# A change to a kernel

A Trainium2 kernel in Tile. Each change is traced through the code before it is run; then its result is given, and at the end why.

## The inputs

From the reference program:

~~~python
D_MODEL = 2048
BATCH = 1
SEQ = 256
DEPTH = 2
GRID_W = 64
CTX_LEN = 256
EPS = 1e-6
NA_HEADS = 16
NA_HEAD_DIM = 128
NA_WIDTH = NA_HEADS * NA_HEAD_DIM
NA_KH = 8
NA_KW = 16
SSD_HEAD_DIM = 64
SSD_WIDTH = D_MODEL
SSD_HEADS = SSD_WIDTH // SSD_HEAD_DIM
SSD_GROUPS = 8
SSD_HPG = SSD_HEADS // SSD_GROUPS
SSD_STATE = 128
SSD_CONV = 5
SSD_CHUNK = 128
SSD_XBC = SSD_WIDTH + 2 * SSD_GROUPS * SSD_STATE
SC_WIDTH = D_MODEL
SC_CONV = 3
MIX_WIDTH = NA_WIDTH + SSD_WIDTH
COL_Q = 0
COL_GATE_A = COL_Q + NA_WIDTH
COL_Z = COL_GATE_A + NA_WIDTH
COL_K = COL_Z + SSD_WIDTH
COL_V = COL_K + NA_WIDTH
COL_XBC = COL_V + NA_WIDTH
COL_DT = COL_XBC + SSD_XBC
EVEN_IN = COL_DT + 2 * SSD_HEADS
ODD_IN = 4 * SC_WIDTH
N_EVEN = (DEPTH + 1) // 2
N_ODD = DEPTH // 2
DEPTH_2 = 1
CHUNK = 64
Q_BLOCK = 128
HEAD_DIM = 128
D_MIX = D_MODEL
D_SB = D_MIX // 2
D_CH = D_MIX - D_SB
N_HEADS_SB = D_SB // HEAD_DIM
N_HEADS_CH = D_CH // HEAD_DIM
LEFT_CHUNKS = 8
BAND = LEFT_CHUNKS + 1
REL_CLIP = 256
def setup_inputs(seed=0):
    out = dict(first_inputs(seed))
    for name, value in second_inputs(seed + 1).items():
        if name != "x":
            out[name + "_2"] = value
    return out
def setup_inputs(seed=0):
    import zlib
    import numpy as np
    out = dict(_drawn_inputs(seed))
    spreads = {}
    factors = {'ctx': 2.874,
     'ssd_conv_b': 7.522,
     'ssd_d': 7.229,
     'ssd_norm_g': 4.451,
     'q_norm_g': 8.0,
     'k_norm_g': 8.0,
     'na_rpb': 8.0,
     'norm_g_2': 6.776,
     'q_norm_g_2': 8.0,
     'k_norm_g_2': 8.0,
     'rel_bias_2': 8.0}
    for name, (base, spread) in spreads.items():
        noise = np.random.default_rng([zlib.crc32(name.encode()), seed]).standard_normal(out[name].shape)
        drawn = base * np.exp(spread * noise) if base else spread * noise
        out[name] = jnp.asarray(drawn.astype(out[name].dtype))
    for name, factor in factors.items():
        out[name] = (out[name] * factor).astype(out[name].dtype)
    return out
~~~

## The kernel

This version passes the check below. Parts that the changes do not touch are left out, as marked.

~~~python
from collections import deque
from contextlib import ExitStack
from itertools import cycle
import concourse.bass as bass
import concourse.tile as tile
from concourse import mybir
from concourse._compat import with_exitstack
F32 = mybir.dt.float32
F32R = mybir.dt.float32r
ACTF = mybir.ActivationFunctionType
ALU = mybir.AluOpType
AXL = mybir.AxisListType
D = 2048
S = 256
KT = D // 128
EPS = 1e-6
NEG = -1e30
Q0, GA0, Z0, K0, V0, XBC0, DT0 = 0, 2048, 4096, 6144, 8192, 10240, 14336
# ... lines 19 to 51 left out
):
    nc = tc.nc
    w_in = w_in[0]
    cst = ctx.enter_context(tc.tile_pool(name="cst", bufs=1))
    wk = ctx.enter_context(tc.tile_pool(name="wk", bufs=1))
# ... lines 57 to 59 left out
    def acc():
        return psp.tile([128, 512], F32, tag="acc", bufs=ACC, name="acc")
    def aux():
        return psp.tile([128, 512], F32, tag="aux", bufs=AUX, name="aux")
    TAGS = {"w8": (8, 2), "y8": (8, 4), "q4": (4, 1), "g4": (4, 1), "pa": (2, 2),
            "a2": (2, 2), "b2": (2, 2), "c2": (2, 2), "d2": (2, 2), "p2": (2, 2), "ac": (2, 1),
            "t1": (1, 2), "u1": (1, 2), "x1": (2, 2), "jk": (0.5, 1)}
    def work(shape, tag, dtype=F32):
        return wk.tile(shape, dtype, tag=tag, bufs=TAGS[tag][1], name=tag)
    def tap(name, ap):
        if taps is not None and name in taps:
            nc.sync.dma_start(out=taps[name], in_=ap)
    def act(out, in_, func=ACTF.Identity, **kw):
        nc.scalar.activation(out=out, in_=in_, func=func, **kw)
    def tt(out, a, b, op, eng=None):
        (eng or nc.vector).tensor_tensor(out=out, in0=a, in1=b, op=op)
    def ts(out, a, s1, op0, s2=None, op1=None):
        if op1 is None:
            nc.vector.tensor_scalar(out=out, in0=a, scalar1=s1, scalar2=None, op0=op0)
        else:
            nc.vector.tensor_scalar(out=out, in0=a, scalar1=s1, scalar2=s2, op0=op0, op1=op1)
    def stt(out, a, s, b, op0, op1):
        nc.vector.scalar_tensor_tensor(out=out, in0=a, scalar=s, in1=b, op0=op0, op1=op1)
    def flat(t):
        return t.rearrange("p a b -> p (a b)")
    def mm(o, lhsT, rhs, start=True, stop=True):
        nc.tensor.matmul(out=o, lhsT=lhsT, rhs=rhs, start=start, stop=stop, skip_group_check=True)
    def tr(o, src, idn=None):
        nc.tensor.transpose(out=o, in_=src, identity=ident if idn is None else idn)
    ADD, SUB, MUL, MAX = ALU.add, ALU.subtract, ALU.mult, ALU.max
    ident = cst.tile([128, 128], F32, name="ident")
    ones = cst.tile([128, 128], F32, name="ones")
# ... lines 92 to 95 left out
    zer_one = cst.tile([128, 3], F32, name="zer_one")
    nc.gpsimd.memset(zer_one, 0.0)
    nc.gpsimd.memset(zer_one[:, 1:2], 1.0)
    def sel(name, keep, step, cm, op, fill, base=0):
        t = cst.tile([128, 128], F32, name=name)
        nc.gpsimd.memset(t, keep)
        nc.gpsimd.affine_select(out=t, in_=t, pattern=[[step, 128]], compare_op=op, fill=fill, base=base, channel_multiplier=cm)
        return t
    nc.gpsimd.affine_select(out=ident, in_=ident, pattern=[[-1, 128]], compare_op=ALU.not_equal, fill=1.0, base=0, channel_multiplier=1)
# ... lines 105 to 115 left out
        for i, nm in enumerate(names):
# ... lines 117 to 121 left out
    x8 = [work([128, D], "y8") for _ in range(4)]
    def vcol(name, k=0, n=1):
        b = col_of[name] + k
        return vecs[:, b:b + n]
    cond = cst.tile([128, KT, 2], F32, name="cond")
# ... lines 127 to 140 left out
        ps = aux()
# ... lines 142 to 149 left out
    def rstd_of(dst, ss, n, inv):
        v = wk.tile([128, 16], F32, tag="rs", bufs=4, name="rsv")
        ts(v[:, 0:n], ss, inv, MUL, EPS, ADD)
        tt(dst, v[:, 0:n], mhalf[:, 0:n], ALU.pow, nc.gpsimd)
    def load_raw(W, kt0, n, col0, ncol):
        raw = wk.tile([128, n, ncol], F32, tag="raw", bufs=4, name="raw")
        nc.sync.dma_start(out=raw, in_=W[kt0 * 128:(kt0 + n) * 128, col0:col0 + ncol].rearrange("(k p) c -> p k c", p=128))
        return raw
# ... lines 158 to 160 left out
        nc.scalar.copy(out=h, in_=raw)
        tt(l, raw, h.bitcast(F32), SUB)
        return h, l
    gqk = cst.tile([128, 1], F32, name="gqk")
# ... lines 165 to 172 left out
        for nm, n in (("conv_w", 160), ("conv_b", 32)):
            ts(vcol(nm, 0, n), vcol(nm, 0, n), 0.5, MUL)
    def token_norms():
        for j in range(4):
            src = (x if j < 2 else con)[0]
# ... lines 178 to 180 left out
        junk = work([128, D], "w8")
        for j in range(4):
            act(junk, x8[j], ACTF.Square, accum_out=ss0[:, j:j + 1])
            rstd_of(rs0[:, j:j + 1], ss0[:, j:j + 1], 1, 1.0 / D)
            ts(x8[j], x8[j], rs0[:, j:j + 1], MUL)
    class Tile_:
# ... lines 187 to 219 stand in the diff
            try:
                next(q[0])
                n -= 1
            except StopIteration:
                q.popleft()
    def drain(q):
        while q:
# ... lines 227 to 234 stand in the diff
            if i == ROWS_AT + 8:
                later_rows()
            if i + LOADS < len(items):
                items[i + LOADS].load()
            if 0 <= i + SPLITS < len(items):
                items[i + SPLITS].prep()
            if i < 0:
                continue
            it = items[i]
            if it.before:
                it.before()
            it.use()
            if it.after:
# ... lines 248 to 255 stand in the diff
            def use(w):
                wh, wl = w
                for j, p in enumerate(ps()):
                    for q, k in enumerate(grp):
                        ah, al = A(k)
                        st, sp = k == k_first, k == k_last
                        if kind == "N":
                            o, t0 = p
                            sl = slice(t0, t0 + 128)
# ... lines 265 to 267 left out
                        else:
                            o, b0, t0, t1 = p
                            sl = slice(j * 128, j * 128 + 128)
# ... lines 271 to 279 left out
    def once(make):
        got = []
        def get():
            if not got:
                got.append(make())
            return got[0]
        return get
    def nps(toks, ncol=512):
        return once(lambda: [(acc()[:, 0:ncol], 128 * k) for k in toks])
    def tps(nb):
        def make():
            tl = [acc() for _ in range(nb // 2)]
            return [(tl[b // 2][:, (b % 2) * 256:(b % 2) * 256 + 256], b % 2 == 0, 0, 256) for b in range(nb)]
        return once(make)
    def bps(nb):
        return once(lambda: [(acc(), True, 0, 512) for _ in range(nb)])
    def banks(ps):
        return [bass.AP(p[0].tensor, p[0].offset, [list(p[0].ap[0]), [1, 512]]) for p in ps()[::2]]
    ada = {}
    for nm in ("sh0", "sc0"):
        ada[nm] = cst.tile([128, KT, 2], F32, name=nm)
    for nm in ("sh1", "sc1"):
# ... lines 302 to 308 stand in the diff
    def modulated(ps, scale_col, shift_col):
        n = len(scale_col)
        h = work([128, n * 256], "c2")
        for j in range(n):
            sl = slice(j * 256, j * 256 + 256)
            if shift_col is None:
                act(h[:, sl], ps[:, sl], scale=scale_col[j])
# ... lines 316 to 375 stand in the diff
            def use(raw):
                if q == 0:
                    box["a"] = a = work([128, 512], "ac")
                    if gate:
                        nc.gpsimd.memset(a, 0.0)
                        nc.sync.dma_start(out=a[0:1], in_=ada_b[layer:layer + 1, 2 * D + blk * 512:2 * D + blk * 512 + 512])
                a = box["a"]
                for k2 in range(2):
                    k = q * 2 + k2
                    if k == 0 and not gate:
                        ts(a, raw[:, k2], cond[:, k, 0:1], MUL)
                    else:
                        stt(a, raw[:, k2], cond[:, k, 0:1], a, MUL, ADD)
                if q == 7:
                    (held if nm == "g0" and blk == 0 else urgent).append(close(blk, a))
            return use
# ... lines 392 to 410 left out
        out_ = []
        for i, it in enumerate(items):
# ... lines 413 to 420 left out
        nc.gpsimd.affine_select(out=m[:, 0:48], in_=m[:, 0:48], pattern=[[1, 48]], compare_op=ALU.is_ge, fill=NEG, base=8 - 63, channel_multiplier=1)
        nc.gpsimd.affine_select(out=m[:, 16:64], in_=m[:, 16:64], pattern=[[-1, 48]], compare_op=ALU.is_ge, fill=NEG, base=7 - 16 + 63, channel_multiplier=-1)
# ... lines 423 to 436 left out
    def y_pairs(hs):
        def get(p):
            if p not in hs:
                t = yT[p // 4][:, (p % 4) * 2:(p % 4) * 2 + 2, :]
                hs[p] = split(flat(t), [128, 512], "a", 16)
            return hs[p]
        def A(k):
            return tuple(t[:, (k % 2) * 256:(k % 2) * 256 + 256] for t in get(k // 2))
        A.get = get
        return A
    def reversed_blocks(ap, n):
        return bass.AP(ap.tensor, ap.offset + n - 1, [list(ap.ap[0]), [n, 256 // n], [-1, n]])
    def softmax_rows(sc, nm):
        rsum = wk.tile([128, 1], F32, tag="rsum", bufs=4, name="rsum")
        act(sc, sc, ACTF.Exp, bias=nm, accum_out=rsum)
# ... lines 452 to 454 left out
    def scored(parts):
        mx = -3.0e38
        for dst, ps, bias in parts:
            m = wk.tile([128, 1], F32, tag="mx", bufs=4, name="mx")
            nc.vector.tensor_tensor_reduce(out=dst, in0=ps, in1=bias, scale=1.0, scalar=mx, op0=ADD, op1=MAX, accum_out=m)
            mx = m
# ... lines 461 to 471 stand in the diff
        rstd_of(r4, ssq, 4, 1.0 / 128)
        d3 = dst.rearrange("p (h e) -> p h e", h=4)
        tt(d3, d3, r4.unsqueeze(2).to_broadcast([128, 4, 128]), MUL)
    def silu_T(dst, ps):
        act(dst, ps, ACTF.Tanh, scale=0.5)
        stt(dst, dst, 1.0, ps, ADD, MUL)
        ts(dst, dst, 0.5, MUL)
    def na_items(g):
        t = {}
        kp, vp, qp, gp = nps(range(4)), nps(range(4)), nps(range(2)), tps(4)
        def k_done():
            t["k"] = work([128, 4, 512], "w8")
            for j in range(4):
                head_normed(t["k"][:, j], kp()[j][0])
        def v_done():
            t["v"] = work([128, 4, 512], "y8")
            for j in range(4):
                act(t["v"][:, j], vp()[j][0], ACTF.Copy)
        def q_done():
            t["q"] = work([128, 2, 512], "q4")
            for j in range(2):
                head_normed(t["q"][:, j], qp()[j][0])
        def g_done():
            t["g"] = work([128, 4, 256], "g4")
            for b, bank in enumerate(banks(gp)):
                silu_T(flat(t["g"][:, 2 * b:2 * b + 2]), bank)
            na_heads(g, t)
        return [product("N", w_in, range(16), K0 + g * 512, 512, kp, A_h, 0, 15, after=k_done),
                product("N", w_in, range(16), V0 + g * 512, 512, vp, A_h, 0, 15, after=v_done),
                product("N", w_in, range(16), Q0 + g * 512, 512, qp, A_h, 0, 15, after=q_done),
                product("T", w_in, range(16), GA0 + g * 512, 512, gp, A_h, 0, 15, after=g_done)]
# ... lines 503 to 553 stand in the diff
        b = work([128, 384], "pa")
        b3 = b.rearrange("p (b c) -> p b c", b=6)
        for hf in range(2):
            src = bass.AP(rpb.tensor, h * 465 + (5 - hf) * 31 + 15 - 63, [[1, 64], [31, 6], [1, 64]])
            nc.sync.dma_start(out=b3[64 * hf:64 * hf + 64], in_=src)
        tt(b3, b3, nwin.unsqueeze(1).to_broadcast([128, 6, 64]), ADD, nc.gpsimd)
        ps = aux()
        for j in range(4):
            tr(ps[:, j * 128:j * 128 + 128], kn[:, j, hs])
        kT = work([128, 512], "b2")
        act(kT, ps, scale=gqk)
        ps = aux()
        for j in range(2):
            tr(ps[:, j * 128:j * 128 + 128], qn[:, j, hs])
        qT = work([128, 256], "t1")
        act(qT.rearrange("p (a b) -> p a b", b=64), reversed_blocks(ps[:, 0:256], 64), ACTF.Copy)
        yield
        sc, pT = [], []
        def scores(t):
            ps = aux()
            mm(ps, qT[:, t * 128:t * 128 + 128], kT)
            s = work([128, 512], "a2")
            o = 128 * (1 - t)
            nm = scored([(s[:, 0:256], ps[:, 0:256], b[:, o:o + 256]),
                         (s[:, 256:512], ps[:, 256:512], zer_one[:, 0:1].to_broadcast([128, 256]))])
            softmax_rows(s, nm)
            sc.append(s)
        def turned(t):
            ps = aux()
# ... lines 583 to 605 left out
        box = {}
        def use_of(i):
            def use(w):
                if i == 0:
                    box["ps"] = acc()
                ps = box["ps"]
                for q in range(8):
                    k = i * 8 + q
                    ah, al = A_h(k)
                    mm(ps, w[:, q], ah, k == 0, False)
                    mm(ps[0:64], w[:, q, 0:64], al, False, k == 15)
                if i == 1:
                    normal.append(ssd_dt(ps))
            return use
# ... lines 620 to 640 left out
        act(u, u, ACTF.Exp, scale=-1.0)
# ... lines 642 to 657 left out
        for _ in range(3):
# ... lines 659 to 665 left out
        ps = aux()
# ... lines 667 to 677 left out
        ps = aux()
# ... lines 679 to 687 left out
        ps = aux()
# ... lines 689 to 698 left out
        src = work([128, nseq, 256], "pa")
        act(src, ps.rearrange("p (s t) -> p s t", s=nseq), ACTF.Copy)
        u = work([128, nseq, 256], "a2")
        act(u, src, scale=vcol("conv_w", 64 + blk), bias=vcol("conv_b", blk))
# ... lines 703 to 709 left out
        ps = aux()
# ... lines 711 to 717 left out
    def ssd_items(sg_i):
# ... lines 719 to 738 left out
        def c_chain():
            for b in range(2):
                cT = work([128, 1, 256], "t1")
                conv_silu(cT, cp()[b][0], 24 + sg_i * 2 + b, 1)
                t["CT"].append(cT)
            yield
        def b_chain():
            late = None
            for b in range(2):
                bT, turn = conv_turned(bp()[b][0], 16 + sg_i * 2 + b, "b2", t["bN"][:, b])
                t["BT"].append(bT)
                if late:
                    late()
                late = turn
                yield
# ... lines 754 to 764 left out
    def ssd_scan(sg_i, gi, BT, BN, CT, xN, sz):
        g = sg_i * 2 + gi
        xs = xN[:, :, gi * 256:gi * 256 + 256]
        hd = lambda d: slice(d * 32 + g * 4, d * 32 + g * 4 + 4)
        r4 = lambda ap: ap.rearrange("p (r e) -> p r e", r=4)
# ... lines 770 to 775 left out
        def decays(q):
            E = []
# ... lines 778 to 788 left out
        E = decays(0)
# ... lines 790 to 792 left out
        ps = aux()
# ... lines 794 to 799 left out
        ps = aux()
# ... lines 801 to 805 left out
        for q in range(2):
# ... lines 807 to 833 left out
            if q == 0:
                E = decays(1)
            yield
            yield
            ps = aux()
            for b in range(2):
                tr(ps[:, b * 128:b * 128 + 128], y[:, b * 128:b * 128 + 128])
# ... lines 841 to 872 stand in the diff
        tot = cst.tile([128, 2], F32, name="tot" + name)
        r = cst.tile([128, 2], F32, name="r" + name)
        hs = []
        def prepare():
            nc.vector.reduce_sum(out=tot, in_=ss, axis=AXL.X)
            rstd_of(r, tot, 2, 1.0 / D)
            for b4 in range(4):
                xn = work([128, 2, 512], "w8")
                for j in range(2):
                    ts(xn[:, j], xs()[j][:, b4 * 512:b4 * 512 + 512], r[:, j:j + 1], MUL)
                for b2 in range(2):
                    ps = aux()
                    for b in range(2):
                        for j in range(2):
                            tr(ps[:, b * 256 + j * 128:b * 256 + j * 128 + 128], xn[:, j, (b2 * 2 + b) * 128:(b2 * 2 + b) * 128 + 128])
# ... lines 888 to 906 stand in the diff
    EVERY = (1, 1, 2, 2)
    items += mixed(v1, more, 1) + mixed(g1, more, 2)
    items += dt_items()
    for g in range(1, 4):
        grp = na_items(g)
        for it, every in zip(grp, EVERY):
            items += mixed(it, more, every)
    assert not more
    for s_i in range(4):
# ... lines 916 to 922 stand in the diff
        if not x1:
# ... lines 924 to 936 stand in the diff
    assert not more
    A1 = cst.tile([128, KT], F32, name="A1")
    prep1, h1 = next_h(lambda: x1, ss1, "1", lambda k: A1[:, k:k + 1], lambda k: ada["sh1"][:, k:k + 1])
    def start_sc():
# ... lines 941 to 947 left out
    for j in range(4):
# ... lines 949 to 971 left out
        def bg_done(bgp=bgp, t=t, j=j):
            for b, bank in enumerate(banks(bgp)):
                kt = j * 4 + b * 2
                dst = yT[kt // 8][:, kt % 8:kt % 8 + 2, :]
                tt(flat(dst), bank, flat(t["g"][:, 2 * b:2 * b + 2]), MUL)
        for off, p_, done in ((2048, cgp, cg_done), (4096, hvp, hv_done), (6144, ggp, gg_done), (0, bgp, bg_done)):
            new = product("T", sc_in[0], range(16), off + j * 512, 512, p_, h1, 0, 15, after=done)
            if j == 0 and off == 2048:
                new[0].before = start_sc
            items += mixed(new, more, 3)
# ... lines 982 to 994 stand in the diff
        for t in sec["cb"]:
            nc.gpsimd.memset(t[64:128, 64:128], NEG)
            nc.gpsimd.memset(t[64:128, 320:384], NEG)
        sec["neg"] = m = work([128, 384], "ac")
# ... lines 999 to 1004 stand in the diff
        qp, kp, vp, gp = nps(range(2)), nps(range(2)), nps(range(2)), tps(4)
# ... lines 1006 to 1022 stand in the diff
        return [product("N", w_in2[0], range(16), base, 512, qp, h2, 0, 15, after=q_done),
                product("N", w_in2[0], range(16), base + 1024, 512, kp, h2, 0, 15, after=k_done),
                product("N", w_in2[0], range(16), base + 2048, 512, vp, h2, 0, 15, after=v_done),
                product("T", w_in2[0], range(16), base + 3072, 512, gp, h2, 0, 15, after=g_done)]
    def ch_head(h, h4, qn, kn, vn, sg):
        hs = slice(h4 * 128, h4 * 128 + 128)
        b = sec["cb"][h % 2]
        R = lambda off, n, w: bass.AP(rel_rev.tensor, h * 320 + off, [[1, n], [1, w]])
# ... lines 1031 to 1034 left out
        ps = aux()
# ... lines 1036 to 1042 left out
        ps = aux()
# ... lines 1044 to 1049 left out
        ps = aux()
# ... lines 1051 to 1055 left out
        ps = aux()
# ... lines 1057 to 1061 left out
    def sb_items(hf):
        base = hf * 512
        t = {}
        qp, kp, vp, gp = tps(4), tps(4), nps(range(2)), tps(4)
        def qk_done(i, p_):
            def done():
# ... lines 1068 to 1082 stand in the diff
        return [product("T", w_in2[0], range(16), base, 512, qp, h2, 0, 15, after=qk_done(0, qp)),
                product("T", w_in2[0], range(16), base + 1024, 512, kp, h2, 0, 15, after=qk_done(1, kp)),
                product("N", w_in2[0], range(16), base + 2048, 512, vp, h2, 0, 15, after=v_done),
                product("T", w_in2[0], range(16), base + 3072, 512, gp, h2, 0, 15, after=g_done)]
    def sb_head(h, h4, qT, kT, vn, sg):
        hs = slice(h4 * 128, h4 * 128 + 128)
        ps = aux()
# ... lines 1090 to 1094 left out
        act(e, e, ACTF.Exp, scale=-1.0)
        act(e, e, ACTF.Ln, bias=1.0)
# ... lines 1097 to 1108 left out
        ps = aux()
        mm(ps[:, 0:256], vn[:, 0, hs], w[:, 0:256], True, False)
        mm(ps[:, 128:256], vn[:, 1, hs], w[:, 256:384], False, True)
        tt(y_tile(h), ps[:, 0:256], sg[:, h4], MUL)
        yield
    second = []
    for hf in range(2):
        second += [it for grp in ch_items(hf) for it in grp]
# ... lines 1117 to 1131 stand in the diff
    "ssd_dt_bias", "ssd_d", "ssd_norm_g", "q_norm_g", "k_norm_g", "na_rpb", "na_ssd_w_out", "sc_w_in",
    "sc_conv_w", "sc_w_out", "norm_g_2", "w_in_2", "q_norm_g_2", "k_norm_g_2", "rel_bias_2", "w_out_2",
]
_OUTS = [((1, 256, 2048), "float32")]
def kernel(**inputs):
# ... lines 1137 to 1143 left out
    for name in _INS:
        a = _np.asarray(inputs[name])
        if name == "rel_bias_2":
            a = a[:, :, ::-1]
        a = _np.ascontiguousarray(a)
        arrays[f"in_{name}_dram"] = a
        args.append(nc.dram_tensor(f"in_{name}_dram", a.shape, _mybir.dt.from_np(a.dtype), kind="ExternalInput").ap())
# ... lines 1151 to 1157 stand in the diff
    return got[0]
~~~

## The check

Each version is built for the chip and then run in the instruction-level simulator with its race detector on. The run must end, and the outputs must be finite and agree with the reference within bounds. A version can fail by a data race, a semaphore race, a deadlock, NaN or inf, wrong values, a read of memory that it has not written, or a refusal by the build. The simulator fills memory that was never written with NaN and refuses most reads of bytes that still belong to an earlier tile. Tile gives a tile its slot at its first write; tiles of one tag take their slots in the order in which the code first writes them, while other ready work may be reordered; a deadlock over slots is found when the kernel is built.

## Change 1, to the kernel above

~~~diff
--- before.py
+++ after.py
@@ -187,33 +187,54 @@
         def __init__(self, W, kt0, n, col0, ncol, use, split_=True, before=None, after=None, steps=1):
             self.src, self.use_, self.split_ = (W, kt0, n, col0, ncol), use, split_
             self.before, self.after, self.steps = before, after, steps
+        raw = None
         def load(self):
-            self.raw = load_raw(*self.src)
+            if self.raw is None:
+                self.raw = load_raw(*self.src)
         def prep(self):
             self.w = split(self.raw, list(self.raw.shape), "w", 3) if self.split_ else self.raw
         def use(self):
             self.use_(self.w)
             self.raw = self.w = None
-    class Pair(Tile_):
-        def __init__(self, tag, kt0, s, use):
-            super().__init__(ada_w[0], kt0, 2, s * 256, 256, use, split_=False)
+    class Quad(Tile_):
+        def __init__(self, tag, kt0, s, use, split_):
+            super().__init__(ada_w[0], kt0, 4, s * 128, 128, use, split_)
             self.tag = tag
         def load(self):
             W, kt0, n, col0, ncol = self.src
-            if self.tag in ("a2", "b2"):
-                self.raw = [work([128, 2, 256], self.tag) for _ in range(2)]
+            if TAGS.get(self.tag, (4, 1))[0] == 2:
+                self.raw = [work([128, 4, 128], self.tag) for _ in range(2)]
             else:
-                t = wk.tile([128, 2, 2, 256], F32, tag="raw", bufs=4, name="raw") if self.tag == "raw" else work([128, 2, 2, 256], self.tag)
+                t = wk.tile([128, 2, 4, 128], F32, tag="raw", bufs=4, name="raw") if self.tag == "raw" else work([128, 2, 4, 128], self.tag)
                 self.raw = [t[:, 0], t[:, 1]]
-            for i in range(2):
-                rows_ = W[(kt0 + i) * 128:(kt0 + i + 1) * 128, 0:2 * D].rearrange("p (w c) -> p w c", w=2)
-                nc.sync.dma_start(out=self.raw[i], in_=rows_[:, :, col0:col0 + ncol])
+            for w in range(2):
+                cols_ = W[kt0 * 128:(kt0 + 4) * 128, w * D + col0:w * D + col0 + ncol]
+                nc.sync.dma_start(out=self.raw[w], in_=cols_.rearrange("(k p) c -> p k c", p=128))
+        def prep(self):
+            if not self.split_:
+                self.w = self.raw
+                return
+            h, l = self.w = [wk.tile([128, 2, 4, 128], F32R, tag=t, bufs=3, name=t) for t in ("wh", "wl")]
+            for w in range(2):
+                nc.scalar.copy(out=h[:, w], in_=self.raw[w])
+                tt(l[:, w], self.raw[w], h[:, w].bitcast(F32), SUB, nc.gpsimd if POOL_LO[w] else None)
     class Stacked(Tile_):
         def prep(self):
             self.w = w = wk.tile(list(self.raw.shape), F32R, tag="wh", bufs=3, name="wh")
             nc.scalar.copy(out=w[:, :, 0:64], in_=self.raw[:, :, 64:128])
             tt(w[:, :, 64:128], self.raw[:, :, 64:128], w[:, :, 0:64].bitcast(F32), SUB)
-    LOADS, SPLITS, ROWS_AT = 8, 2, 16
+    LOADS, SPLITS, ROWS_AT = 8, 2, 74
+    ADA_RING = ("a2", "raw", "b2", "pa", "raw", "p2")
+    PARTS = {"k": list(range(0, 17, 2)), "v": list(range(0, 17, 2)), "q": [0, 4, 16], "g": [0, 16]}
+    AMONG = ["", ""] + ["k", "v"] * 7
+    AFTER, READY = "qqkv", 2
+    AT = 2
+    PARTED = "TSTS" * 16
+    EARLY = 1
+    POOL_LO = (0, 0)
+    ONES = 0
+    LAST1, LAST2 = (256, 256), (256, 256)
+    X_AT = 2
     urgent, normal = deque(), deque()
     def step(q, n=1):
         while q and n:
@@ -227,8 +248,10 @@
             step(q)
     def run(items):
         for i in range(-LOADS, len(items)):
-            if i == 2 - LOADS:
+            if i == X_AT - LOADS:
                 token_norms()
+                for it in ahead:
+                    it.load()
             if i == ROWS_AT:
                 for r in range(2, len(ends)):
                     load_rows(r)
@@ -248,8 +271,8 @@
                 it.after()
             step(urgent, 1)
             step(normal, it.steps)
-    def product(kind, W, kts, col0, ncol, ps, A, k_first, k_last, before=None, after=None, steps=1):
-        n = 1024 // ncol
+    def product(kind, W, kts, col0, ncol, ps, A, k_first, k_last, before=None, after=None, steps=1, n=None):
+        n = n or 1024 // ncol
         kts = list(kts)
         items = []
         def use_of(grp):
@@ -302,7 +325,16 @@
         ada[nm] = cst.tile([128, KT], F32, name=nm)
     gates, held = {}, []
     A0 = cst.tile([128, KT, 2], F32, name="A0")
-    pick = [zer_one[:, j:j + 2] for j in (1, 0)]
+    cond4 = work([128, 4, 32], "ac")
+    nc.gpsimd.memset(cond4, 0.0)
+    nc.gpsimd.tensor_copy(out=cond4[:, :, 0:2], in_=cond[:, 0:4])
+    condp = work([128, KT, 4], "u1", F32R)
+    nc.vector.tensor_copy(out=condp[:, :, 0:2], in_=cond)
+    tt(condp[:, :, 2:4], cond, condp[:, :, 0:2].bitcast(F32), SUB)
+    sel4 = cst.tile([128, 2], F32, name="sel4")
+    nc.gpsimd.memset(sel4, 0.0)
+    for q in range(8):
+        nc.gpsimd.affine_select(out=sel4, in_=sel4, pattern=[[-1, 2]], compare_op=ALU.not_equal, fill=1.0, base=-32 * (q // 2) - 2 * (q % 2), channel_multiplier=1)
     hT = [None] * KT
     def A_h(k):
         return hT[k]
@@ -316,60 +348,48 @@
             else:
                 act(h[:, sl], ps[:, sl], scale=scale_col[j], bias=shift_col[j])
         return split(h, [128, n * 256], "a", 16)
-    TAGS_A = ("raw", "a2", "raw", "b2", "raw", "raw", "a2", "b2")
-    TAGS_B = ("raw", "a2", "raw", "b2", "raw", "raw", "a2", "b2")
-    prod_tags = cycle(("x1", "x1", "ac"))
-    PE_PAIRS = [(2,5)]*4+[(3,)]*4
-    DVE_PAIRS = [(0,4,7)]*4+[(0,4,7)]*4
+    ADA_TAGS = cycle(ADA_RING)
     def ada0_slab(s):
         box = {}
-        ON_PE, ON_DVE = PE_PAIRS[s], DVE_PAIRS[s]
-        def use_of(i):
-            def use(raw):
+        def use_of(i, parts):
+            def use(w):
                 if i == 0:
                     box["ps"] = aux()
-                    box["acc"] = [work([128, 2, 256], "p2" if s % 2 else "pa") for _ in range(2)]
-                for k2 in range(2):
-                    k = i * 2 + k2
-                    if i in ON_PE:
-                        mm(box["ps"][0:2], cond[:, k], flat(raw[k2]), k == ON_PE[0] * 2, False)
-                        continue
-                    for j in range(2):
-                        a, r, col = box["acc"][j], raw[k2], cond[:, k, j:j + 1]
-                        if k == 0:
-                            ts(a, r, col, MUL)
-                        elif j == 0 or i in ON_DVE:
-                            stt(a, r, col, a, MUL, ADD)
-                        else:
-                            pr = work([128, 2, 256], next(prod_tags))
-                            act(pr, r, ACTF.Copy, scale=col)
-                            tt(a, a, pr, ADD, nc.gpsimd)
-                if i == 7:
+                ps = box["ps"]
+                for q in range(4):
+                    k = i * 4 + q
+                    if parts:
+                        for h in range(2):
+                            mm(ps[q * 32:q * 32 + 4, 0:256], condp[:, k], w[h][:, :, q], False, i == 3)
+                    else:
+                        for h in range(2):
+                            mm(ps[q * 32:q * 32 + (32 if i == 0 else 2), h * 128:h * 128 + 128], cond4[:, q] if i == 0 else cond[:, k],
+                               w[h][:, q], i == 0 and h == 0, i == 3)
+                if i == 3:
                     urgent.append(finish())
             return use
         def finish():
-            ps_r = box["ps"]
-            for j in range(2):
-                mm(ps_r[0:2], pick[j], flat(box["acc"][j]), j == 0 and not ON_PE, True)
-            row = work([2, 512], "d2")
-            act(row, ps_r[0:2], ACTF.Copy)
-            yield
-            ps_d = aux()
-            for b in range(4):
-                tr(ps_d[:, b * 2:b * 2 + 2], row[:, b * 128:b * 128 + 128], ident[0:2, 0:2])
-            for wi, nm in enumerate(("sh0", "sc0")):
-                tt(ada[nm][:, 2 * s:2 * s + 2, :], ps_d[:, wi * 4:wi * 4 + 4].rearrange("p (k j) -> p k j", k=2),
-                   vcol("b_" + nm, 2 * s, 2).unsqueeze(2).to_broadcast([128, 2, 2]), ADD)
-            stt(A0[:, 2 * s:2 * s + 2, :], ada["sc0"][:, 2 * s:2 * s + 2, :], 1.0,
-                vcol("ng0", 2 * s, 2).unsqueeze(2).to_broadcast([128, 2, 2]), ADD, MUL)
-            for k in (2 * s, 2 * s + 1):
-                ps = aux()
-                for j in range(4):
-                    tr(ps[:, j * 128:j * 128 + 128], x8[j][:, k * 128:k * 128 + 128])
-                hT[k] = modulated(ps, [A0[:, k, j:j + 1] for j in range(2)], [ada["sh0"][:, k, j:j + 1] for j in range(2)])
-                yield
-        tags = TAGS_A if s < 4 else TAGS_B
-        return [Pair(tags[i], i * 2, s, use_of(i)) for i in range(8)]
+            ps = box["ps"]
+            row = work([128, 256], "d2")
+            act(row, ps[:, 0:256], ACTF.Copy)
+            yield
+            px = aux()
+            for j in range(4):
+                tr(px[:, j * 128:j * 128 + 128], x8[j][:, s * 128:s * 128 + 128])
+            for w in range(2):
+                mm(ps[:, 256 + w * 2:258 + w * 2], row[:, w * 128:w * 128 + 128], sel4)
+            for w, nm in enumerate(("sh0", "sc0")):
+                ts(ada[nm][:, s, :], ps[:, 256 + w * 2:258 + w * 2], vcol("b_" + nm, s), ADD)
+            ts(A0[:, s, :], ada["sc0"][:, s, :], 1.0, ADD, vcol("ng0", s), MUL)
+            ps = px
+            hT[s] = modulated(ps, [A0[:, s, j:j + 1] for j in range(2)], [ada["sh0"][:, s, j:j + 1] for j in range(2)])
+            yield
+        out_ = []
+        for i in range(4):
+            tag = next(ADA_TAGS)
+            parts = i > 0 and PARTED[s * 4 + i] == "S"
+            out_.append(Quad(tag, i * 4, s, use_of(i, parts), parts))
+        return out_
     def ada_later(layer, part, nm):
         gate = part == 2
         def use_of(blk, q, box):
@@ -461,11 +481,11 @@
         nm = wk.tile([128, 1], F32, tag="nmx", bufs=4, name="nmx")
         ts(nm, mx, -1.0, MUL)
         return nm
-    def head_normed(dst, ps):
+    def head_normed(dst, ps, scale=1.0):
         ssq = wk.tile([128, 4], F32, tag="ssq", bufs=4, name="ssq")
         r4 = wk.tile([128, 4], F32, tag="r4", bufs=4, name="r4")
         if ps is not None:
-            act(dst, ps, ACTF.Copy)
+            act(dst, ps, ACTF.Copy, scale=scale)
         for h in range(4):
             jk = work([128, 128], "jk")
             act(jk, dst[:, h * 128:h * 128 + 128], ACTF.Square, accum_out=ssq[:, h:h + 1])
@@ -503,51 +523,64 @@
     def na_heads(g, t):
         for h4 in range(4):
             normal.append(na_head(g * 4 + h4, h4, t["k"], t["v"], t["q"], t["g"]))
-    def na_halves():
+    def na_parts():
         t = {}
-        def two(toks):
-            return once(lambda: [(f()[:, 0:512], 128 * k) for k, f in zip(toks, (acc, aux))])
-        def t_():
-            def make():
-                tl = [acc(), aux()]
-                return [(tl[b // 2][:, (b % 2) * 256:(b % 2) * 256 + 256], b % 2 == 0, 0, 256) for b in range(4)]
-            return once(make)
-        def spill(nm, shape, tag, bk):
-            def done():
-                t[nm] = work(shape, tag)
-                d = t[nm].rearrange("p a b -> p (a b)")
-                for i, bank in enumerate(bk()):
-                    act(d[:, i * 512:i * 512 + 512], bank, ACTF.Copy)
-            return done
-        def normed(nm, bk):
-            def done():
-                for i, bank in enumerate(bk()):
-                    d = t[nm][:, i]
+        def k_done(bk):
+            for i, bank in enumerate(bk):
+                d = t["k"][:, i]
+                if PARTS["k"] != [0, 16]:
                     tt(d, bank, d, ADD)
-                    head_normed(d, None)
-            return done
-        out_ = {}
-        kp, qp, vp, gp = [[f(), f()] for f in (lambda: nps(range(4)), lambda: two(range(2)), lambda: nps(range(4)), t_)]
-        whole = lambda ps: (lambda: [p[0] for p in ps()])
-        T_banks = lambda ps: (lambda: banks(ps))
-        def v_done():
+                else:
+                    act(d, bank, ACTF.Copy)
+                head_normed(d, None)
+        def q_done(bk):
+            for i, bank in enumerate(bk):
+                d = t["q"][:, i]
+                if len(PARTS["q"]) > 2:
+                    tt(d, bank, d, ADD)
+                else:
+                    act(d, bank, ACTF.Copy)
+                head_normed(d, None)
+        def v_done(bk):
             part = t["v"]
             t["v"] = work([128, 4, 512], "y8")
-            for i, bank in enumerate(whole(vp[1])()):
+            for i, bank in enumerate(bk):
                 tt(t["v"][:, i], bank, part[:, i], ADD)
-        def g_done():
-            for b, bank in enumerate(banks(gp[1])):
-                d = flat(t["g"][:, 2 * b:2 * b + 2])
-                tt(bank, bank, d, ADD)
+        def g_done(bk):
+            for i, bank in enumerate(bk):
+                d = flat(t["g"][:, 2 * i:2 * i + 2])
+                if len(PARTS["g"]) > 2:
+                    tt(bank, bank, d, ADD)
                 silu_T(d, bank)
             na_heads(0, t)
-        for nm, kind, col0, ps, bk, shape, tag, done in (
-                ("k", "N", K0, kp, whole, [128, 4, 512], "w8", normed("k", whole(kp[1]))),
-                ("q", "N", Q0, qp, whole, [128, 2, 512], "q4", normed("q", whole(qp[1]))),
-                ("v", "N", V0, vp, whole, [128, 4, 512], "w8", v_done),
-                ("g", "T", GA0, gp, T_banks, [128, 4, 256], "g4", g_done)):
-            out_[nm + "0"] = product(kind, w_in, range(8), col0, 512, ps[0], A_h, 0, 7, after=spill(nm, shape, tag, bk(ps[0])))
-            out_[nm + "1"] = product(kind, w_in, range(8, 16), col0, 512, ps[1], A_h, 8, 15, after=done)
+        def after_of(nm, ps, first, last, shape, tag, done, T):
+            def after():
+                bk = banks(ps) if T else [p[0] for p in ps()]
+                if first:
+                    t[nm] = work(shape, tag)
+                if last:
+                    done(bk)
+                    return
+                d = t[nm].rearrange("p a b -> p (a b)")
+                for i, bank in enumerate(bk):
+                    sl = slice(i * 512, i * 512 + 512)
+                    if first:
+                        act(d[:, sl], bank, ACTF.Copy)
+                    else:
+                        tt(d[:, sl], bank, d[:, sl], ADD)
+            return after
+        out_ = {}
+        for nm, kind, col0, make, shape, tag, done in (
+                ("k", "N", K0, lambda: nps(range(4)), [128, 4, 512], "w8", k_done),
+                ("q", "N", Q0, lambda: nps(range(2)), [128, 2, 512], "q4", q_done),
+                ("v", "N", V0, lambda: nps(range(4)), [128, 4, 512], "w8", v_done),
+                ("g", "T", GA0, lambda: tps(4), [128, 4, 256], "g4", g_done)):
+            out_[nm] = []
+            cuts = PARTS[nm]
+            for a, b in zip(cuts, cuts[1:]):
+                ps = make()
+                out_[nm] += product(kind, w_in, range(a, b), col0, 512, ps, A_h, a, b - 1, n=1 if nm in "kv" and a < ONES else None,
+                                    after=after_of(nm, ps, a == 0, b == 16, shape, tag, done, kind == "T"))
         return out_
     def na_head(h, h4, kn, vn, qn, sg):
         hs = slice(h4 * 128, h4 * 128 + 128)
@@ -841,32 +874,39 @@
             for b in range(2):
                 act(y_tile(16 + g * 2 + b)[:, sl], ps[:, b * 128:b * 128 + 128], ACTF.Copy, scale=vcol("ssd_g", g * 2 + b))
         yield
-    def out_items(W, nkt, A, evac, parts, before_part=None):
+    def out_items(W, nkt, A, evac, parts, before_part=None, behind=None, last=(512,)):
         items = []
         allk = [k for p in parts for k in p]
         k0, k1 = allk[0], allk[-1]
-        for groups in ((0, 1), (2,), (3,)):
-            ps = {g: nps(range(2)) for g in groups}
+        cols_ = [(0, 512), (512, 512), (1024, 512)]
+        for n in last:
+            cols_.append((sum(cols_[-1]), n))
+        for groups in (cols_[:2], *([g] for g in cols_[2:])):
+            ps = {g: nps(range(2), g[1]) for g in groups}
             for pi, part in enumerate(parts if len(groups) > 1 else [allk]):
                 for g in groups:
-                    new = product("N", W, part, g * 512, 512, ps[g], A, k0, k1)
-                    if len(groups) > 1 and g == 0 and before_part and pi in before_part:
+                    new = product("N", W, part, *g, ps[g], A, k0, k1)
+                    if g[0] == 0 and before_part and pi in before_part:
                         new[0].before = before_part[pi]
                     if pi == len(parts) - 1 or len(groups) == 1:
-                        new[-1].after = (lambda g=g, ps=ps: [evac(g, j, ps[g]()[j][0]) for j in range(2)])
+                        def done(g=g, ps=ps, i=cols_.index(g)):
+                            for j in range(2):
+                                evac(i, slice(g[0], sum(g)), j, ps[g]()[j][0])
+                            if behind:
+                                urgent.append(behind(*g))
+                        new[-1].after = done
                     items += new
         return items
     def residual(gate, src, dst, ss):
-        def evac(g, j, ps):
-            sl = slice(g * 512, g * 512 + 512)
-            t = work([128, 512], "c2")
+        def evac(i, sl, j, ps):
             if gate is not None:
-                tt(t, ps, gates[gate][:, g], MUL)
+                t = work([128, sl.stop - sl.start], "c2")
+                tt(t, ps, flat(gates[gate])[:, sl], MUL)
                 ps = t
             d = dst(j, sl)
             tt(d, ps, src(j, sl), ADD)
             if ss is not None:
-                act(t, d, ACTF.Square, accum_out=ss[:, j, g:g + 1])
+                act(t, d, ACTF.Square, accum_out=ss[:, j, i:i + 1])
             return d
         return evac
     def next_h(xs, ss, name, scale, shift):
@@ -888,19 +928,48 @@
                     k = b4 * 4 + b2 * 2
                     hs.append(modulated(ps, [scale(k), scale(k + 1)], None if shift is None else [shift(k), shift(k + 1)]))
         return prepare, lambda k: tuple(t[:, (k % 2) * 256:(k % 2) * 256 + 256] for t in hs[k // 2])
+    def scaled_h(xs, ss, name, scale):
+        box, hs = {}, [None] * 8
+        def columns(col0, ncol):
+            yield
+            for p in range(col0 // 256, (col0 + ncol) // 256):
+                ps = aux()
+                for b in range(2):
+                    for j in range(2):
+                        tr(ps[:, b * 256 + j * 128:b * 256 + j * 128 + 128], xs()[j][:, (2 * p + b) * 128:(2 * p + b) * 128 + 128])
+                hs[p] = modulated(ps, [scale(2 * p), scale(2 * p + 1)], None)
+                yield
+        def factors():
+            tot = cst.tile([128, 2], F32, name="tot" + name)
+            box["r"] = r = cst.tile([128, 2], F32, name="r" + name)
+            nc.vector.reduce_sum(out=tot, in_=ss, axis=AXL.X)
+            rstd_of(r, tot, 2, 1.0 / D)
+            yield
+            rb = work([128, 2, 128], "t1")
+            for j in range(2):
+                ts(rb[:, j], ones, r[:, j:j + 1], MUL)
+            yield
+            ps = aux()
+            for j in range(2):
+                mm(ps[:, j * 128:j * 128 + 128], rb[:, j], ident)
+            box["R"] = work([128, 256], "u1")
+            act(box["R"], ps[:, 0:256], ACTF.Copy)
+            yield
+        return columns, factors, box, lambda k: tuple(t[:, (k % 2) * 256:(k % 2) * 256 + 256] for t in hs[k // 2])
     items = []
-    hv = na_halves()
-    k0, k1, q0, q1, v0, v1, g0, g1 = [hv[n] for n in ("k0", "k1", "q0", "q1", "v0", "v1", "g0", "g1")]
-    among = [[], k0[0:1] + q0[0:1], k0[1:2] + q0[1:2], k0[2:3] + q0[2:3],
-             k0[3:4] + q0[3:4] + v0[0:3], v0[3:4] + g0, k1[0:1] + q1[0:1], k1[1:2] + q1[1:2]]
-    for s in range(8):
+    first = na_parts()
+    ahead = first["k"][:EARLY]
+    for s in range(16):
         sl_ = ada0_slab(s)
-        n = len(among[s])
-        for i, it in enumerate(among[s]):
-            sl_.insert(3 + i + i * 5 // max(n, 1), it)
+        for i, nm in enumerate(AMONG[s]):
+            sl_.insert(AT + (4 // len(AMONG[s]) + 1) * i, first[nm].pop(0))
         items += sl_
-    items += k1[2:3] + q1[2:3] + k1[3:] + q1[3:]
-    k1[3].before = lambda: drain(urgent)
+    for i, nm in enumerate(AFTER):
+        it = first[nm].pop(0)
+        if i == READY:
+            it.before = lambda: drain(urgent)
+        items.append(it)
+    v1, g1 = first["q"], first["g"]
     more = sum(ada_later(1, 0, "sh1") + ada_later(1, 1, "sc1"), [])
     gate_blocks = ada_later(0, 2, "g0")
     more += gate_blocks.pop(0)
@@ -916,7 +985,7 @@
         items += sum(ssd_items(s_i), [])
     x1 = []
     def x_src(j, sl):
-        t = work([128, 512], "d2")
+        t = work([128, sl.stop - sl.start], "d2")
         nc.scalar.dma_start(out=t, in_=x[0][j * 128:j * 128 + 128, sl])
         return t
     def x1_dst(j, sl):
@@ -924,13 +993,13 @@
             x1.extend(work([128, D], "y8") for _ in range(2))
         return x1[j][:, sl]
     ya, yb = list(range(16)), list(range(16, 32))
-    ss1 = cst.tile([128, 2, 4], F32, name="ss1")
+    ss1 = cst.tile([128, 2, 3 + len(LAST1)], F32, name="ss1")
     def all_first():
         drain(urgent)
         drain(normal)
         for i, y in enumerate(yT):
             tap(f"yT{i}", y)
-    new = out_items(w_out[0], 32, y_pairs({}), residual("g0", x_src, x1_dst, ss1), [ya, yb], {1: all_first})
+    new = out_items(w_out[0], 32, y_pairs({}), residual("g0", x_src, x1_dst, ss1), [ya, yb], {1: all_first}, last=LAST1)
     new[1].before = lambda: urgent.extend(held)
     more = sum(gate_blocks, [])
     items += mixed(new, more, 2)
@@ -982,13 +1051,13 @@
     assert not more
     ss2 = cst.tile([128, 2, 4], F32, name="ss2")
     x1_at = lambda j, sl: x1[j][:, sl]
-    items += out_items(sc_out[0], 16, y_pairs({}), residual("g1", x1_at, x1_at, ss2), [list(range(12)), list(range(12, 16))])
-    prep2, h2 = next_h(lambda: x1, ss2, "2", lambda k: vcol("ng2", k), None)
+    columns2, factors2, norm2, h2 = scaled_h(lambda: x1, ss2, "2", lambda k: vcol("ng2", k))
+    items += out_items(sc_out[0], 16, y_pairs({}), residual("g1", x1_at, x1_at, ss2), [list(range(12)), list(range(12, 16))], behind=columns2)
     sec = {}
     def start_second():
         for j in range(2):
             tap(f"x2_{j}", x1[j])
-        prep2()
+        urgent.append(factors2())
         yT.clear()
         y_tile(15)
         sec["cb"] = [work([128, 384], "pa") for i in range(2)]
@@ -999,6 +1068,9 @@
         nc.gpsimd.memset(m, 0.0)
         for o in (0, 256):
             nc.gpsimd.affine_select(out=m[:, o:o + 128], in_=m[:, o:o + 128], pattern=[[1, 128]], compare_op=ALU.is_gt, fill=NEG, base=0, channel_multiplier=-1)
+    def by_R(dst, bank, by=1.0):
+        two = lambda ap: ap.rearrange("p (s t) -> p s t", s=2)
+        stt(two(dst), two(bank), by, norm2["R"].unsqueeze(1).to_broadcast([128, 2, 256]), MUL, MUL)
     def ch_items(hf):
         base = 4096 + hf * 512
         t = {}
@@ -1006,17 +1078,18 @@
         def q_done():
             t["qk"] = work([128, 2, 2, 512], "w8")
             for j in range(2):
-                head_normed(t["qk"][:, 0, j], qp()[j][0])
+                head_normed(t["qk"][:, 0, j], qp()[j][0], norm2["r"][:, j:j + 1])
         def k_done():
             for j in range(2):
-                head_normed(t["qk"][:, 1, j], kp()[j][0])
+                head_normed(t["qk"][:, 1, j], kp()[j][0], norm2["r"][:, j:j + 1])
         def v_done():
             t["v"] = work([128, 2, 512], "q4")
             for j in range(2):
-                act(t["v"][:, j], vp()[j][0], ACTF.Copy)
+                act(t["v"][:, j], vp()[j][0], ACTF.Copy, scale=norm2["r"][:, j:j + 1])
         def g_done():
             t["g"] = work([128, 4, 256], "g4")
             for b, bank in enumerate(banks(gp)):
+                by_R(bank, bank)
                 silu_T(flat(t["g"][:, 2 * b:2 * b + 2]), bank)
             for h4 in range(4):
                 normal.append(ch_head(hf * 4 + h4, h4, t["qk"][:, 0], t["qk"][:, 1], t["v"], t["g"]))
@@ -1068,15 +1141,16 @@
                 if i == 0:
                     t["qk"] = work([128, 2, 4, 256], "w8")
                 for b, bank in enumerate(banks(p_)):
-                    act(flat(t["qk"][:, i, 2 * b:2 * b + 2]), bank, ACTF.Copy, scale=128.0 ** -0.5 if i == 0 else 1.0)
+                    by_R(flat(t["qk"][:, i, 2 * b:2 * b + 2]), bank, 128.0 ** -0.5 if i == 0 else 1.0)
             return done
         def v_done():
             t["v"] = work([128, 2, 512], "q4")
             for j in range(2):
-                act(t["v"][:, j], vp()[j][0], ACTF.Copy)
+                act(t["v"][:, j], vp()[j][0], ACTF.Copy, scale=norm2["r"][:, j:j + 1])
         def g_done():
             t["g"] = work([128, 4, 256], "g4")
             for b, bank in enumerate(banks(gp)):
+                by_R(bank, bank)
                 silu_T(flat(t["g"][:, 2 * b:2 * b + 2]), bank)
             for h4 in range(4):
                 normal.append(sb_head(hf * 4 + h4, h4, t["qk"][:, 0], t["qk"][:, 1], t["v"], t["g"]))
@@ -1117,15 +1191,14 @@
         second += [it for grp in sb_items(hf) for it in grp]
     second[0].before = start_second
     items += second
-    add2 = residual(None, x1_at, lambda j, sl: work([128, 512], "d2"), None)
-    def last_evac(g, j, ps):
-        d = add2(g, j, ps)
-        nc.sync.dma_start(out=out[0][j * 128:j * 128 + 128, g * 512:g * 512 + 512], in_=d)
+    add2 = residual(None, x1_at, lambda j, sl: work([128, sl.stop - sl.start], "d2"), None)
+    def last_evac(i, sl, j, ps):
+        nc.sync.dma_start(out=out[0][j * 128:j * 128 + 128, sl], in_=add2(i, sl, j, ps))
     def all_second():
         drain(urgent)
         drain(normal)
     early = [0, 1, 2, 3, 8, 9, 10, 11, 12, 13, 14, 15]
-    items += out_items(w_out2[0], 16, y_pairs({}), last_evac, [early, [4, 5, 6, 7]], {1: all_second})
+    items += out_items(w_out2[0], 16, y_pairs({}), last_evac, [early, [4, 5, 6, 7]], {1: all_second}, last=LAST2)
     run(items)
 _INS = [
     "x", "c", "ctx", "c_ctx", "ada_w", "ada_b", "norm_g", "na_ssd_w_in", "ssd_conv_w", "ssd_conv_b", "ssd_a_log",
@@ -1151,7 +1224,7 @@
     for i, (shape, dtype) in enumerate(_OUTS):
         dt = _mybir.dt.from_np(_np.dtype(dtype))
         args.append(nc.dram_tensor(f"out_{i}_dram", shape, dt, kind="ExternalOutput").ap())
-    with _tile.TileContext(nc) as tc:
+    with _tile.TileContext(nc, linearize=True) as tc:
         two_blocks(tc, *args)
     r = _run(nc, [arrays], core_ids=[0])
     got = tuple(r.results[0][f"out_{i}_dram"] for i in range(len(_OUTS)))
~~~

### Trace

1. Hunks in diff order.
 - `Tile_.load` skips a second load. `Pair` becomes `Quad`: 4 k-tiles, 128 columns, two halves, tags a2/raw/b2/pa/p2, plus wh/wl.
 - New constants: `ROWS_AT` 74, `AMONG`, `PARTS`.
 - `run` loads `ahead` after `token_norms`.
 - `product` gains `n`.
 - New `cond4` (ac), `condp` (u1, F32R) and `sel4`. `ada0_slab` is rewritten for 16 slabs on aux banks.
 - `head_normed` gains `scale`. `na_halves` becomes `na_parts` (acc banks, w8/q4/y8/g4).
 - `out_items` and `residual` take column slices; `ss1` has 5 columns.
 - `scaled_h` replaces `next_h` for the second norm; `by_R` is new.
 - The last evacuation is rewritten, and `linearize=True` is set.

2. Slab PSUM flags. For i=0, `cond4[:, q]` (32 columns) writes `ps[q*32:q*32+32, 0:128]` with start, then columns 128:256 without. By the Trainium skill's PSUM page, start clears the bank's bits on that quadrant only. So h=0 overwrites and sets its columns; h=1 finds its bits clear and overwrites. Quadrants 1 to 3 repeat this independently. All 128 partitions × 256 columns are therefore written before `act(row, ps[:, 0:256], ACTF.Copy)`. Later trips (i=1..3) add without start, onto set bits. No unwritten row reaches `row`.

3. Slab arithmetic. `PARTED` "TSTS" makes i=1 and i=3 split. There `condp[:, k]` has four columns, hi0 hi1 lo0 lo1, and `w[h][:, :, q]` is [128,2,128], 256 elements for a [4,256] output. Rows 2 and 3 receive the low part of cond. `sel4` fills where p = j + 32(q//2) + 2(q%2), so it sums rows 32b+j and 32b+2+j for b=0..3. Rows 2 and 3 were set to zero by `cond4`'s cleared columns and then receive the low part. `mm(ps[:, 256 + w * 2:258 + w * 2], ...)` starts a fresh group in the same bank after 0:256 was copied out; w=1 clears bits again but adds onto nothing. `ada` and `A0` come out as [128,2] per slab. The values are right.

4. Operand legality. Can an F32R matmul write at partitions 32, 64 and 96? The skill's PSUM page mentions that float32r matmuls force col_grp=0xf, but states no refusal, and its measured clearing and setting follow the written quadrants. Its tensor-engine page allows column starts at 0/32/64/96. Printed F32R outputs elsewhere begin at partition 0, so this is a new access. No printed rule refuses it; it stays a risk.

5. hT order. `AMONG[2]` is "k", inserted after quads 0 and 1 of slab 2. It needs hT[0] and hT[1]. Slab 1's finish is queued at its i=3 and stepped once there (row). Slab 2 i=0 steps it again, and `hT[1]` is set before that yield. The k item comes two items later. In the middle, slab 8's k part reads hT[6] and hT[7], from slabs 6 and 7. At the end, slab 15's v part reads 12 and 13. The last k and v parts read 14 and 15; `it.before = lambda: drain(urgent)` sits on the k item of "qqkv". The two q items before it read only 0..3. Closed.

6. `na_parts` counts. k and v have 8 parts of 2 k-tiles, one item each: 7 go among the slabs, 1 after. q has 2 + 6 items, g has 8. The first part writes `t[nm]` with Copy, later ones add, and the last runs `done`. v's y8 tile follows the last x8 read, because the drain comes earlier. Ada work to be mixed is 32+32+8 = 72 items. Taking `mixed` as one extra per `every` items, the room is 6+4+72 = 82, so `assert not more` holds.

7. Rows. `later_rows` now runs at item 82. Slabs and first parts take 64+14+4 = 82 items, indices 0..81. `na_heads` (with `gqk`) and the first `close` come after that. Slab vectors were needed at the very start in the earlier order too, before item 16, so they belong to the first rows. No read precedes its write.

8. Buffers. `cond4` holds ac's only slot until slab 15's i=0; the next printed ac user is `ada_later`, afterwards. `condp` takes one of two u1 slots. Quad tiles are 4·128·4 = 2 KiB, the size of the 2 KiB tags, or 4 KiB for raw and wh/wl. Five raw tiles can be wanted at once: r16, k, r19, v and r22, against 4 buffers. r22's load then has to wait for k's split, which the code writes just afterwards. The split depends on k's earlier load and on `wh` and `wl` slots that earlier-written matmuls free, so this wait ends if the scheduler may proceed with other work. All-product stretches ask for more than four as well.

9. `linearize=True`. Would strict program order turn step 8's wait into a cycle? If slots were demanded in exact written order, yes. What the option imposes is not shown by any printed line, and the Trainium skill does not say. This cannot carry a verdict, but it lowers confidence.

10. Second norm. `columns2` builds h from x1 without the factor. `mm(ps..., rb[:, j], ident)` gives out[m,n] = r[n], so R holds r along tokens. N products scale by `r` per partition; T products by `by_R`. The v copy and head norms follow suit. The last `columns` is queued at the final sc_out item. Its two blocks land at second items 0 and 1, `r` at item 2, R at item 4, while `q_done` is at item 7. hs[7] is needed only at item 7. Tag "a" (16): 8 y pairs plus 8 h2 pairs fit, once h1's are released. R stays in u1 while the heads run; their deciding lines are left out.

11. `out_items`. Columns are 0, 512, 1024, then 1536 and 1792 with 256 each, so `i` runs 0..4 into `ss1`'s 5 columns. For sc_out `i` is 0..3 into `ss2`'s 4. `flat(gates[gate])[:, sl]` covers the same columns as the indexed form. Without a gate, `ss` is None, so the missing `t` is never touched. Output slices cover 0..2048 exactly once.

12. Weighing. No certain fault follows from the printed lines. The riskiest new access is the slab accumulation in four quadrants of one bank, closed by `i == 0 and h == 0` starting each quadrant. Open risks are the F32R writes at nonzero quadrants, u1 held by R, and the linearize option meeting the raw ring, where a build-time slot deadlock would be the likeliest failure. The forecast is a pass with moderate confidence.

Verdict before the run: it passes the check (chance of passing: 62 in 100).

### Result

The version deadlocked.

~~~text
DeadlockException: Deadlock detected!
Tile a2_237 (needed by I-239, InstDMACopy from kernel.py::212) is waiting for a slot of tag 'a2' (without tag= or offset=, a tile's tag is its name) of pool 'wk' (bufs=2); all of that tag's slots are held by a2_186, a2_187.
If the tiles on a line above must be live at the same time, raise bufs= for their tag or give some of them another tag.
  line 1227, in kernel: with _tile.TileContext(nc, linearize=True) as tc:
~~~

## Trying a fix

Steps 9 and 12 left this open as a risk and judged it on `raw`; the message names `a2`. Slab 0 takes a2, raw, b2, pa and slab 1 takes raw, p2, a2, raw. Items 0 and 6 therefore use `a2`, two tiles each against bufs=2. `LOADS` is 8, so item 6 is loaded at i=-2, while the matmuls that release item 0's tiles, likely a2_186 and a2_187, are written at i=0. The load of a2_237 must be free to wait for later-written work. `linearize=True`, set by the change at line 1227, evidently pins written order and closes the cycle. A repair can restore reordering. Shortening `LOADS` would have to suit every ring, `raw` with bufs=4 included; dropping the option cures all such waits.

~~~diff
--- before.py
+++ after.py
@@ -1225,5 +1225,5 @@
         dt = _mybir.dt.from_np(_np.dtype(dtype))
         args.append(nc.dram_tensor(f"out_{i}_dram", shape, dt, kind="ExternalOutput").ap())
-    with _tile.TileContext(nc, linearize=True) as tc:
+    with _tile.TileContext(nc) as tc:
         two_blocks(tc, *args)
     r = _run(nc, [arrays], core_ids=[0])
~~~

Item 0's matmuls need nothing from item 6, so they can run while that load waits, as the earlier version did with nearer reuse of `a2` under the same `LOADS`. The same holds for `raw`, whose loads wait only on earlier splits or uses. Tracing reached the context's exit, so `assert not more` held. Hidden risks remain: `R` holding a `u1` slot, left-out users of `ac`, the four-quadrant accumulation, and numerical bounds. A pass is the likelier outcome. Chance of passing: 80 in 100.

The patched version was refused by the build.

~~~text
DOES NOT COMPILE: (Matmult: I-275)Source Kernel "kernel:"File "kernel.py",line 86 [INTERNAL_ERROR] [NCC_IXCG864] ISA check failed
 6# 0x000055CE0536859B in bin/walrus_driver
[cut]
~~~

### A second try, on top of the first

The slot deadlock is gone; an ISA refusal behind it now shows, cut after its stack. Line 86 is `mm`. Counting tiles and instructions on from a2_237 and I-239, item 0's eight F32 matmuls are 255 to 262, item 1's first two are 273 and 274 at partition 0, and I-275 is its `q` = 1, `h` = 0 matmul. It is the first F32R matmul writing at partition 32, the access step 4 named. By the Trainium skill's PSUM page, float32r matmuls force col_grp to 0xf, so likely only start 0 encodes. The change's `ps[q * 32:q * 32 + 4, 0:256]` sets it off. A repair must give every split matmul output partition 0. Since `sel4` sums the four bands anyway, rows 0 to 3 can take every `q`, keeping the split.

~~~diff
--- before.py
+++ after.py
@@ -361,5 +361,5 @@
                     if parts:
                         for h in range(2):
-                            mm(ps[q * 32:q * 32 + 4, 0:256], condp[:, k], w[h][:, :, q], False, i == 3)
+                            mm(ps[0:4, 0:256], condp[:, k], w[h][:, :, q], False, i == 3)
                     else:
                         for h in range(2):
~~~

I-273 and I-274 already had this output form and were not the ones refused. Rows 0 to 3 of columns 0:256 are written and their bits set by item 0, so each split matmul adds, and `sel4` yields the same sums in another order. Bands 1 to 3 now end without a stop flag, as `ps[64:128]` does in the dt product. Remaining risks are narrow F32 writes at partitions 32 to 96, left-out users of `u1`, and numerical bounds. Chance of passing: 77 in 100.

The patched version passed the check.

The build's pass confirms both patches together: slots are granted under free ordering, and the split matmuls encode at partition 0. The instruction numbering from I-239 to I-275 stays an inference that the pass fits. The patched version was not run on a chip. It cures both faults. It gives up the pinned order, which the change had set, and the separate bands of the split products; the plain F32 products keep theirs.

## Why change 1 failed

The rule for the first fault comes from the check's statement that other ready work may be reordered, which `linearize=True` withdraws: a load written before the last use of its slot's holder can then never start. The old kernel also loaded a2 early (entries 1 and 6 of `TAGS_A`, with `LOADS` 8); its free ordering protected it.

The second fault's rule, borne out by the refusal and the pass, is that the build takes these split F32R matmuls with their output at partition 0 and refused one at partition 32. The F32 products in the same bands were not refused.

On a chip. The build stops while the instructions are being ordered, so no program exists and nothing reaches a chip.

The trace in hindsight. Step 8 counted only the raw ring. It checked the 2 KiB tags for size ("the size of the 2 KiB tags") and never counted their slots against `LOADS`.

Step 9 asked the right question, answered "If slots were demanded in exact written order, yes", and then set it aside because the option's meaning was not shown. Its name and the loss of the plain form of `TileContext` said enough: the early load had relied on reordering.

Step 8's raw count stands: quads 16, 19 and 22 with one k and one v item make five tiles for four buffers. Under written order that is a later wait of the same kind, never reached; the patched version lets it end. Step 12 named the right mechanism as likeliest but on the wrong tag, and still forecast a pass.

Step 4 asked about the second fault and held the forced col_grp against it, but took the absence of a stated refusal as leave to go on. A mask that covers all four column groups fits badly with an output that starts at partition 32, and that was the stronger sign.

To carry over. When a change makes Tile keep written order, take each tag loaded ahead of use and, at every load, compare its slots with the tiles already loaded whose last use is not yet written; a wait that reordering used to end then becomes a deadlock. Check as well where each F32R matmul's output starts, since a start partition that F32 may use can be refused for F32R.
